# A change to a kernel

A Trainium2 kernel in raw Bass. Each change is traced through the code before it is run; then its result is given, and at the end why.

## The inputs

From the reference program:

~~~python
D_MODEL = 1024
BATCH = 1
SEQ = 256
DEPTH = 2
MEM_LEN = 256
N_EVEN = (DEPTH + 1) // 2
N_ODD = DEPTH // 2
D_FF = 2816
NORM_EPS = 1e-6
ATTN_BLOCK = 128
RET_HEADS = 4
RET_DK = 128
RET_DV = 128
RET_CHUNK = 128
RET_ROPE_BASE = 10000.0
SSM_HEADS = 8
SSM_HEAD_DIM = 64
SSM_D_INNER = SSM_HEADS * SSM_HEAD_DIM
SSM_D_STATE = 64
SSM_GROUPS = 2
SSM_CONV = 4
SSM_CHUNK = 128
SSM_CONV_DIM = SSM_D_INNER + 2 * SSM_GROUPS * SSM_D_STATE
EVEN_SPLITS = (RET_HEADS * RET_DK, RET_HEADS * RET_DK, RET_HEADS * RET_DV, RET_HEADS * RET_DV, SSM_D_INNER, SSM_CONV_DIM, SSM_HEADS)
EVEN_IN = sum(EVEN_SPLITS)
EVEN_MIX = RET_HEADS * RET_DV + SSM_D_INNER
NSA_HEADS = 8
NSA_KV_HEADS = 2
NSA_HEAD_DIM = 64
NSA_CMP_BLOCK = 32
NSA_CMP_STRIDE = 16
NSA_CMP_HIDDEN = 256
NSA_SEL_BLOCK = 64
NSA_TOPN = 16
NSA_WINDOW = 512
NSA_SEL_QBLOCK = 64
NSA_FORCE_SCORE = 1e6
SWA_HEADS = 8
SWA_KV_HEADS = 2
SWA_HEAD_DIM = 64
SWA_WINDOW = 128
ODD_IN = sum(ODD_SPLITS)
XATTN_HEADS = 4
~~~

The reference program's inputs, by name, type and shape:

~~~text
x: float32 [1, 256, 1024]
mem: float32 [1, 256, 1024]
norm_w: float32 [2, 4, 1024]
final_norm_w: float32 [1024]
mem_norm_w: float32 [1024]
ffn_w_gate: float32 [2, 2, 1024, 2816]
ffn_w_up: float32 [2, 2, 1024, 2816]
ffn_w_down: float32 [2, 2, 2816, 1024]
xattn_wq: float32 [2, 1024, 1024]
xattn_wkv: float32 [2, 1024, 2048]
xattn_wo: float32 [2, 1024, 1024]
even_w_in: float32 [1, 1024, 3336]
even_w_out: float32 [1, 1024, 1024]
ssm_conv_w: float32 [1, 4, 768]
ssm_conv_b: float32 [1, 768]
ssm_dt_bias: float32 [1, 8]
ssm_a_log: float32 [1, 8]
ssm_d: float32 [1, 8]
ssm_norm_w: float32 [1, 512]
odd_w_in: float32 [1, 1024, 2072]
odd_w_out: float32 [1, 1024, 1024]
nsa_cmp_pe: float32 [1, 2, 32, 64]
nsa_cmp_w1: float32 [1, 2, 2048, 256]
nsa_cmp_w2: float32 [1, 2, 256, 64]
swa_sinks: float32 [1, 8]
~~~

## The kernel

This version passes the check below. Parts that the changes do not touch are left out, as marked.

~~~python
from contextlib import ExitStack
import numpy as np
import concourse.bass as bass
from concourse import mybir
F32 = mybir.dt.float32
F32R = mybir.dt.float32r
BF16 = mybir.dt.bfloat16
ALU = mybir.AluOpType
ACT = mybir.ActivationFunctionType
AX = mybir.AxisListType
P = 128
SEQ, MEM, D = 256, 256, 1024
TT = SEQ // P
KT = D // P
DFF = 2816
CW = 256
FJ = DFF // CW
CHUNK = KT * CW
EPS = 1e-6
RING = 3
BIG = 1e30
RET_H, DK = 4, 128
# ... lines 23 to 26 left out
HD, NH = 64, 8
N_CMP, CMP_STRIDE, CMP_BLK = 15, 16, 32
# ... lines 29 to 57 left out
    scale = DK ** -0.5
# ... lines 59 to 78 left out
FFN_CHUNKS = 3 * FJ
# ... lines 80 to 88 left out
    for layer in range(2):
# ... lines 90 to 112 left out
def build(nc, d, out):
    at, n_chunks = chunk_plan()
    ctx = ExitStack()
    with ctx:
        def sb(name, shape, dt=F32):
            return ctx.enter_context(nc.sbuf_tensor(name, shape, dt))
        def sem(name):
            return ctx.enter_context(nc.semaphore(name))
        ps = ctx.enter_context(nc.psum_tensor("ps", [P, 8, 512], F32))
        x = sb("x", [P, TT, D])
        xn = sb("xn", [P, TT, D])
        hT = sb("hT", [P, KT, 2, SEQ], F32R)
        hT_hi, hT_lo = hT[:, :, 0, :], hT[:, :, 1, :]
        memT_hi = sb("memT_hi", [P, KT, MEM], F32R)
        memT_lo = sb("memT_lo", [P, KT, MEM], F32R)
        raw = sb("raw", [P, RING, CHUNK])
        w_hi = sb("w_hi", [P, RING, CHUNK], F32R)
        w_lo = sb("w_lo", [P, RING, CHUNK], F32R)
        xk = sb("xk", [P, KT, MEM])
        xv = sb("xv", [P, TT, D])
        norm_w = sb("norm_w_rows", [P, D])
        consts = sb("consts", [P, CONST_W])
        masks_f = xk[:, 0:3, :].rearrange("p a b -> p (a b)")
        masks = sb("masks", [P, MASK_W], BF16)
        msum = sb("msum", [P, 4])
# ... lines 138 to 143 stand in the diff
        small_w_lo = sb("small_w_lo", [P, SMALL_W], F32R)
        conv_w = sb("conv_w", [P, CONV_W, XT])
        conv_b = sb("conv_b", [P, XT])
        head_rows = sb("head_rows", [P, 4, SSM_H])
# ... lines 148 to 154 left out
        def part(at_, shape):
            size = int(np.prod(shape))
            assert at_ + size <= ARENA, (at_, shape)
            v = arena[:, at_:at_ + size]
            if len(shape) == 1:
                return v
            names = "abcde"[:len(shape)]
            sizes = {k: s for k, s in zip(names[1:], shape[1:])}
            return v.rearrange(f"p ({' '.join(names)}) -> p {' '.join(names)}", **sizes)
# ... lines 164 to 174 left out
        ident = const("ident")
        mem_rows = xv[:, :, :]
        raw_in = [sem(f"raw_in{i}") for i in range(RING)]
        hi_done = sem("hi_done")
        lo_done = sem("lo_done")
        chunks_used = sem("chunks_used")
        small_in = sem("small_in")
        x_in = [sem(f"x_in{t}") for t in range(TT)]
        ident_in = sem("ident_in")
        mem_in = sem("mem_in")
        norm_w_in = sem("norm_w_in")
        out_sent = sem("out_sent")
        consts_made = sem("consts_made")
        small_w_set = sem("small_w_set")
        row_done = sem("row_done")
        smalls_split = sem("smalls_split")
        neg_half_set = sem("neg_half_set")
        sq_done = sem("sq_done")
        rstd_done = sem("rstd_done")
        xn_done = sem("xn_done")
        transposed = sem("transposed")
# ... lines 196 to 202 stand in the diff
        gu_hi_done = sem("gu_hi_done")
        gu_done = sem("gu_done")
        oT_hi_done = sem("oT_hi_done")
        oT_done = sem("oT_done")
        kv_read = sem("kv_read")
        act_step, dve_step, pool_step = sem("act_step"), sem("dve_step"), sem("pool_step")
# ... lines 209 to 218 stand in the diff
            kind = name[0]
            if kind == "even":
# ... lines 221 to 238 left out
            if kind == "wq":
                return [(("k", CW), w_view(d["xattn_wq"][layer][:, i * CW:(i + 1) * CW]))]
            src = d["xattn_wo"][layer] if kind == "wo" else d["even_w_out" if layer == 0 else "odd_w_out"][0]
            return [(("k", D), src[2 * P * i:2 * P * (i + 1), :].rearrange("(k p) c -> p k c", p=P))]
# ... lines 243 to 248 stand in the diff
            slot = n % RING
            if n in named and named[n][0] == "odd" and named[n][1][0] == "q":
                src = raw[:, slot, :].rearrange("p (k g i c) -> p k g i c", g=2, i=2, c=HD)
                hi, lo = (w[:, slot, :].rearrange("p (k i g c) -> p k i g c", g=2, i=2, c=HD) for w in (w_hi, w_lo))
                return [(hi[:, :, i, :, :], lo[:, :, i, :, :], src[:, :, :, i, :]) for i in range(2)]
            return [(w_hi[:, slot, :], w_lo[:, slot, :], raw[:, slot, :])]
        def slot_k(n, width):
            return raw[:, n % RING, :].rearrange("p (k c) -> p k c", c=width)
        g_act = part(0, [512])
# ... lines 258 to 263 stand in the diff
            xpad = part(0, [XT, SEQ + 3])
            ld = xk[:, :, :].rearrange("p k c -> p (k c)").rearrange("p (t h s) -> p t h s", t=TT, h=SSM_H)
# ... lines 266 to 364 left out
        def small_loads():
            rows = [d["ssm_dt_bias"][0], d["ssm_a_log"][0], d["ssm_d"][0], d["swa_sinks"][0]]
            w_in = {"dt": d["even_w_in"][0][:, EVEN_IN - SSM_H:EVEN_IN], "gate": d["odd_w_in"][0][:, 1280:1304]}
            loads = [(consts[:, P:], d["consts"][:, P:]), (masks_f, d["masks"]),
                     (small_w[:, DT_AT:GATE_AT].rearrange("p (k c) -> p k c", k=KT), w_view(w_in["dt"])),
                     (small_w[:, GATE_AT:GATE_AT + KT * 3 * NH].rearrange("p (k c) -> p k c", k=KT),
                      w_view(w_in["gate"])),
                     (w2[:, 0, :, :], d["nsa_cmp_w2"][0, 0].rearrange("(t p) c -> p t c", p=P)),
                     (w2[:, 1, :, :], d["nsa_cmp_w2"][0, 1].rearrange("(t p) c -> p t c", p=P)),
                     (ssm_nw[:, :], d["ssm_norm_w"][0].partition_broadcast(P))]
            loads += [(head_rows[:, i, :], r.partition_broadcast(P)) for i, r in enumerate(rows)]
            return loads
        def strided_loads():
            loads = [(conv_b[:, :], d["ssm_conv_b"][0].rearrange("(t p) -> p t", p=P))]
            loads += [(conv_w[:, w, :], d["ssm_conv_w"][0, w].rearrange("(t p) -> p t", p=P))
                      for w in range(CONV_W)]
            loads += [(pe_pairs[:, kv, :], d["nsa_cmp_pe"][0, kv].rearrange("(i r) c -> (r c) i", r=2))
                      for kv in range(2)]
            return loads
        SMALL = 16 * (len(small_loads()) + len(strided_loads()))
        @block.sync
        def _(sp):
            def load(n, dst_view, src):
                if n >= RING:
                    sp.wait_ge(lo_done, n - RING + 1)
                sp.dma_start(dst_view, src).then_inc(raw_in[n % RING], 16)
            def named_chunks(first, last):
                for n in range(first, last):
                    if n >= RING:
                        sp.wait_ge(lo_done, n - RING + 1)
                    for (kind, arg), src in pieces_of(named[n]):
                        dst = slot_k(n, arg) if kind == "k" else slot_k(n, CW)[:, :, arg:arg + P]
                        sp.dma_start(dst, src).then_inc(raw_in[n % RING], 16)
            def ffn(layer, which, first=False):
                base = at["ffn", layer, which]
# ... lines 400 to 423 stand in the diff
            for t in range(TT):
                sp.dma_start(x[:, t, :], d["x"][0, t * P:(t + 1) * P, :]).then_inc(x_in[t], 16)
            ffn(0, 0, first=True)
            named_chunks(at["ffn", 0, 0] + FFN_CHUNKS, at["ffn", 0, 1])
            ffn(0, 1)
            named_chunks(at["ffn", 0, 1] + FFN_CHUNKS, at["ffn", 1, 0])
            ffn(1, 0)
            named_chunks(at["ffn", 1, 0] + FFN_CHUNKS, at["ffn", 1, 1])
# ... lines 432 to 438 stand in the diff
        @block.scalar
        def _(act):
            made, steps = [0], [0]
            def step(ins):
                steps[0] += 1
                ins.then_inc(act_step, 1)
                act.wait_ge(act_step, steps[0])
            def hi_upto(limit):
                for n in range(made[0], min(limit, n_chunks)):
                    act.wait_ge(raw_in[n % RING], landed(n))
                    if n >= RING:
                        act.wait_ge(chunks_used, n - RING + 1)
                    for hi, _, src in parts_of(n):
                        ins = nc.scalar.activation(hi, src, ACT.Copy)
                    ins.then_inc(hi_done, 1)
                    made[0] = n + 1
            def squares(v, src, ready, ahead=0, tiles=(0, 1)):
                for t in tiles:
                    if t:
                        hi_upto(ahead)
                    for h in range(2):
                        ready(t, h)
                        squared = ps[:, 2 * t + h, :] if v != 1 else mem_squares[:, t, h, :]
                        nc.scalar.activation(squared, src[:, t, h * 512:(h + 1) * 512], ACT.Square,
                                             scale=D ** -0.5, accum_out=msum[:, 2 * t + h:2 * t + h + 1])\
                          .then_inc(sq_done, 1)
            def evac_hi(w, dst, tiles=(0, 1)):
                for t in tiles:
# ... lines 467 to 474 stand in the diff
                    if v == 0:
# ... lines 476 to 487 stand in the diff
            def kv_chunk(layer, i):
                act.wait_ge(chunks_used, at["kv", layer, i] + 1)
                pv = ps[:, KV_BANK[layer][i], :].rearrange("p (a c) -> p a c", a=2)
                dst = xk[:, 2 * i:2 * i + 2, :] if i < 4 else xv[:, :, (i - 4) * CW:(i - 3) * CW]
                nc.scalar.activation(dst, pv, ACT.Copy).then_inc(kv_read, 1)
                hi_upto(at["kv", layer, i] + 4)
            def ffn(layer, which):
                f, base = 2 * layer + which, at["ffn", layer, which]
                def gate_out(j, used):
                    act.wait_ge(chunks_used, used)
                    if not isinstance(j, int) or j + f:
# ... lines 499 to 505 stand in the diff
                def up_out(j, used):
                    act.wait_ge(chunks_used, used)
                    if not isinstance(j, int) or j + f:
                        act.wait_ge(up_read, j + f * FJ)
                    nc.scalar.activation(up_lo, ps[:, 2:4, SEQ:], ACT.Copy).then_inc(up_copied, 1)
                def hidden(count, dst):
                    act.wait_ge(mult_done, count)
                    nc.scalar.activation(dst, gu.rearrange("p (k c) -> p k c", k=2),
                                         ACT.Copy).then_inc(gu_hi_done, 1)
                def turn(j, between=lambda c: None):
                    def split(m):
                        act.wait_ge(raw_in[m % RING], (j - 1) * 16 + landed(m))
                        act.wait_ge(chunks_used, (j - 1) * 3 + (m - RING + 1))
                        nc.scalar.activation(w_hi[:, m % RING, :], raw[:, m % RING, :], ACT.Copy).then_inc(hi_done, 1)
                    gate_out(j, j * 3 + base)
                    split(base + 2 + RING)
                    silu(j)
                    between(0)
                    up_out(j, j * 3 + (base + 1))
                    split(base + 3 + RING)
                    between(1)
                    act.wait_ge(chunks_used, j * 3 + (base + 2))
                    hidden(j + (f * FJ + 1), gu_hi)
                    split(base + 4 + RING)
# ... lines 530 to 545 stand in the diff
                silu(FJ - 1)
                up_out(FJ - 1, base + FFN_CHUNKS - 2)
                hidden((f + 1) * FJ, gu_hi_last)
# ... lines 549 to 551 left out
            def cross(layer):
                u = 4 * layer
                wq, wo = at["wq", layer, 0], at["wo", layer, 0]
# ... lines 555 to 805 left out
        def _(dve):
            made, steps, r = [0], [0], [0]
            V = nc.vector
            def step(ins):
                steps[0] += 1
                ins.then_inc(dve_step, 1)
                dve.wait_ge(dve_step, steps[0])
            def lo_upto(limit):
                for n in range(made[0], min(limit, n_chunks)):
                    dve.wait_ge(hi_done, n + 1)
                    for hi, lo, src in parts_of(n):
                        ins = V.tensor_tensor(lo, src, hi.bitcast(F32), ALU.subtract)
                    ins.then_inc(lo_done, 1)
# ... lines 819 to 855 stand in the diff
                    for h in range(2):
                        if t == 0 or h == 0:
                            dve.wait_ge(row_done, 3 * (r[0] - 1) + 2 * t + h + 1)
# ... lines 859 to 873 stand in the diff
                def product(j):
                    dve.wait_ge(silu_done, j + (f * FJ + 1))
                    dve.wait_ge(up_read, j + (f * FJ + 1))
                    if not isinstance(j, int) or j + f:
                        dve.wait_ge(gu_done, j + f * FJ)
                    V.tensor_tensor(gu, g_act, up.rearrange("p m c -> p (m c)"), ALU.mult).then_inc(mult_done, 1)
                def hidden_lo(j, hi, lo):
                    dve.wait_ge(gu_hi_done, j + (f * FJ + 1))
                    V.tensor_tensor(lo, gu.rearrange("p (k c) -> p k c", k=2), hi.bitcast(F32),
                                    ALU.subtract).then_inc(gu_done, 1)
                def turn(j, between=lambda c: None):
                    def split(m):
                        dve.wait_ge(hi_done, (j - 1) * 3 + (m + 1))
                        V.tensor_tensor(w_lo[:, m % RING, :], raw[:, m % RING, :],
                                        w_hi[:, m % RING, :].bitcast(F32), ALU.subtract).then_inc(lo_done, 1)
                    gate_sum(j)
                    split(base + 2 + RING)
                    between(0)
                    up_sum(j)
                    product(j)
                    split(base + 3 + RING)
                    between(1)
                    hidden_lo(j, gu_hi, gu_lo)
                    split(base + 4 + RING)
                    between(2)
                lo_upto(base + 3)
                gate_sum(0)
                lo_upto(base + 4)
                up_sum(0)
                product(0)
# ... lines 904 to 913 stand in the diff
                up_sum(FJ - 1)
                product(FJ - 1)
# ... lines 916 to 922 stand in the diff
                def maxima(h):
                    dve.wait_ge(xs_["s_mm"], u + h + 1)
                    V.tensor_reduce(cr.nmax[:, 2 * h:2 * h + 2], ps[:, 4 + h, :].rearrange("p (t c) -> p t c", t=2),
                                    axis=AX.X, op=ALU.max, negate=True).then_inc(xs_["nmax"], 1)
                def probabilities(h):
                    dve.wait_ge(xs_["p_exp"], 2 * (u + h + 1))
                    step(V.reciprocal(cr.fac[:, 2 * h:2 * h + 2], cr.rs[:, 2 * h:2 * h + 2]))
                    V.tensor_tensor(cr.p[:, h, :, :], cr.p[:, h, :, :],
                                    cr.fac[:, 2 * h:2 * h + 2].unsqueeze(2).to_broadcast([P, 2, MEM]),
                                    ALU.mult).then_inc(xs_["p_done"], 1)
# ... lines 933 to 936 left out
                    probabilities(h - 1)
                probabilities(XH - 1)
# ... lines 939 to 945 stand in the diff
                if i:
                    dve.wait_ge(es["rot_done"], i)
                pair = ps[:, e % 3, :].rearrange("p (t h i two) -> p t h i two", t=TT, h=2, two=2)
                cosr, sinr = const("cos", TT, 64), const("sin", TT, 64)
                for t in range(TT):
                    c, s = (v[:, t, :].unsqueeze(1).to_broadcast([P, 2, 64]) for v in (cosr, sinr))
                    for r, (which, table) in enumerate(((0, c), (1, s), (0, s), (1, c))):
                        ins = V.tensor_tensor(ev.rot[r][:, t, :, :],
                                              pair[:, t, :, :, which], table, ALU.mult)
                ins.then_inc(es["rot_read"], 1)
# ... lines 956 to 1155 left out
            def compress_in():
                dve.wait_ge(os_["pick_mm"], 1)
                for kv in range(2):
                    pairs = ps[:, 4, kv * 256:(kv + 1) * 256].rearrange("p (g n i) -> p g n i", g=2, i=8)
                    for half in range(2):
                        for g in range(2):
                            ins = V.tensor_tensor(
# ... lines 1163 to 1166 left out
                ins.then_inc(os_["xc_done"], 1)
                dve.wait_ge(os_["xc_hi_done"], 1)
                V.tensor_tensor(od.xc_lo, od.xc.rearrange("p k i g n -> p (k i g n)"), od.xc_hi.bitcast(F32),
                                ALU.subtract).then_inc(os_["xc_lo_done"], 1)
            def mem_rows_done(c):
                if c < 2:
                    norm_rows(1, tiles=(c,))
                else:
# ... lines 1175 to 1181 stand in the diff
            even()
# ... lines 1183 to 1191 stand in the diff
            odd()
# ... lines 1193 to 1199 stand in the diff
        def _(pool):
            G = nc.gpsimd
            steps = [0]
            def step(ins):
                steps[0] += 1
# ... lines 1205 to 1214 stand in the diff
                return G.tensor_tensor(dst, tmp, neg_half[:, 0:width], ALU.pow)
            def norm(v):
                for t in range(TT):
                    pool.wait_ge(sq_done, 4 * v + 2 * t + 2)
                    step(G.tensor_scalar(msq[:, t:t + 1], msum[:, 2 * t:2 * t + 1], msum[:, 2 * t + 1:2 * t + 2], EPS,
# ... lines 1220 to 1227 stand in the diff
                for i in range(4):
                    pool.wait_ge(es["rot_read"], i + 1)
                    a, b, c, e = ev.rot
                    dst = ev.q_rot if i < 2 else ev.k_rot
                    for t in range(TT):
# ... lines 1233 to 1235 left out
                        ins = G.tensor_tensor(dst[:, t, hs, 1, :], r[2], r[3], ALU.add)
                    ins.then_inc(es["rot_done"], 1)
# ... lines 1238 to 1246 left out
                G.tensor_tensor(ev.xh[:, 1], ev.xh[:, 1],
                                head_rows[:, 2, :].unsqueeze(2).to_broadcast([P, SSM_H, HP]),
                                ALU.mult).then_inc(es["dx_done"], 1)
# ... lines 1250 to 1253 left out
            def seg_weights(t):
                pool.wait_ge(es["conv_done"], 3)
                pool.wait_ge(es["dta_done"], 1)
# ... lines 1257 to 1263 stand in the diff
            norm(0)
            norm(1)
            pool.wait_ge(small_in, SMALL)
            norm(2)
            even()
            for v in range(3, 10):
                norm(v)
                if v == norm_no(1, 1):
                    pool.wait_ge(hT_done, 4 * SETS["norm", 1, 1] + 4)
                    G.memset(od.kcT, 0.0)
                    G.memset(od.xc_hi_wide[:, 960:].bitcast(F32), 0.0)
                    G.memset(od.xc_lo_wide[:, 960:].bitcast(F32), 0.0).then_inc(os_["zeros_set"], 1)
        @block.tensor
        def _(pe):
            mm = nc.tensor.matmul
# ... lines 1279 to 1282 left out
            def cols(w, n, k, width, lo, hi):
                return w[:, n % RING, k * width + lo:k * width + hi]
            def to_features(n, dst, a_hi, a_lo, tiles=(0, 1), col0=0):
                for m in tiles:
                    lo, hi = col0 + m * P, col0 + (m + 1) * P
                    for k in range(KT):
                        last = product3(dst[:, m * SEQ:(m + 1) * SEQ],
# ... lines 1290 to 1302 stand in the diff
                for t in tiles:
                    ts = slice(t * P, (t + 1) * P)
                    for k in range(KT):
# ... lines 1306 to 1309 left out
            def down(n, a_hi, a_lo, first, final, last_bank=None):
                for t in range(TT):
                    ts = slice(t * P, (t + 1) * P)
                    for h in range(2):
                        if last_bank and t and h:
                            last_bank()
                        for k in range(2):
                            last = product3(ps[:, 4 + 2 * t + h, :], a_hi[:, k, ts], a_lo[:, k, ts],
                                            cols(w_hi, n, k, D, h * 512, (h + 1) * 512),
                                            cols(w_lo, n, k, D, h * 512, (h + 1) * 512),
                                            first and k == 0, final and k == 1)
                        if final and 2 * t + h < 3:
                            last.then_inc(row_done, 1)
# ... lines 1323 to 1355 stand in the diff
                    last = product3(ps[:, 3, 0:SEQ], small_w_hi[:, c0:c0 + P], small_w_lo[:, c0:c0 + P],
                                    hT_hi[:, k, :], hT_lo[:, k, :], k == 0, k == KT - 1)
# ... lines 1358 to 1364 left out
            def ffn(layer, which):
                f, base = 2 * layer + which, at["ffn", layer, which]
# ... lines 1367 to 1384 stand in the diff
                    hidden_down(j + f * FJ, n + 2, first, False)
                turn(1, True)
                with pe.Fori(2, FJ) as j:
# ... lines 1388 to 1727 left out
            def values(r):
# ... lines 1729 to 1737 left out
                for h in range(4):
                    out_ps = ps[64 * (h % 2):64 * (h % 2) + 64, bank, (h // 2) * SEQ:(h // 2 + 1) * SEQ]
                    first = True
                    for w in units:
# ... lines 1742 to 1747 left out
                        first = False
                    if a == 1:
# ... lines 1750 to 1755 stand in the diff
            pe.wait_ge(smalls_split, 1)
            even()
# ... lines 1758 to 1787 left out
~~~

## The check

Each version is built for the chip and then run in the instruction-level simulator with its race detector on. The run must end, and the outputs must be finite and agree with the reference within bounds. A version can fail by a data race, a semaphore race, a deadlock, NaN or inf, wrong values, a read of memory that it has not written, or a refusal by the build. The simulator fills memory that was never written with NaN and refuses most reads of bytes that still belong to an earlier tile. The race detector takes semaphore waits and drains, with what follows from them, as order. Queue order serves between TensorE's matmuls and transposes, except in the row-tile case below; on another engine it does not order a compute instruction's write after an earlier compute instruction's read, whatever the distance. It also counts as data races, when nothing orders them, two engines on one PSUM bank and 32-partition quadrant, reads included; two matmuls from different row tiles of one tiling mode into one bank and quadrant; and two Pool instructions in which different Q7 cores both read or both write the same 16 partitions, the cores being counted from each operand's start partition. A wait on an engine's compute instruction covers its earlier compute instructions. Most reads of SBUF or PSUM bytes last written under another tensor's name are refused, padding included.

## Change 1, to the kernel above

~~~diff
--- before.py
+++ after.py
@@ -138,6 +138,8 @@
         msq = sb("msq", [P, 16])
         rstd = sb("rstd", [P, 2])
         neg_half = sb("neg_half", [P, 8])
+        half_rstd = sb("half_rstd", [P, 2])
+        norm_cols = sb("norm_cols", [P, 2 * 4 * KT])
         DT_AT, GATE_AT, SMALL_W = 0, KT * SSM_H, KT * SSM_H + KT * 3 * NH + 120
         small_w = xk[:, :, :].rearrange("p k c -> p (k c)")[:, 1024:1024 + SMALL_W]
         small_w_hi = sb("small_w_hi", [P, SMALL_W], F32R)
@@ -196,7 +198,10 @@
         hT_hi_done = sem("hT_hi_done")
         hT_done = sem("hT_done")
         x_added = sem("x_added")
-        gate_copied, gate_read = sem("gate_copied"), sem("gate_read")
+        gate_copied, gate_read, gate_scaled = sem("gate_copied"), sem("gate_read"), sem("gate_scaled")
+        norm_flat_in, norm_cols_mm, norm_cols_done = sem("norm_flat_in"), sem("norm_cols_mm"), sem("norm_cols_done")
+        first_half_done, cols_hi_done, half_done = sem("first_half_done"), sem("cols_hi_done"), sem("half_done")
+        row_mm, row_read = sem("row_mm"), sem("row_read")
         up_copied, up_read = sem("up_copied"), sem("up_read")
         silu_done = sem("silu_done")
         mult_done = sem("mult_done")
@@ -209,10 +214,16 @@
         SETS = {("norm", 0, 0): 0, "mem": 1, ("norm", 0, 1): 2, "mix0": 3, ("norm", 0, 2): 4,
                 ("norm", 0, 3): 5, ("norm", 1, 0): 6, ("norm", 1, 1): 7, ("norm", 1, 2): 8,
                 ("norm", 1, 3): 9}
-        def row_bank(w, t, kh):
-            return 2 * t + kh
         def norm_no(layer, i):
             return 1 + 4 * layer + i if layer or i else 0
+        ROWS = {v: i for i, v in enumerate((1, 2, 3, 6, 7, 9))}
+        HI_SETS = {w: i for i, w in enumerate((SETS["mem"], SETS["norm", 0, 1], SETS["mix0"], SETS["norm", 0, 2],
+                                               SETS["norm", 1, 1], SETS["norm", 1, 2]))}
+        def block_order(w):
+            return [(0, 0), (1, 0), (0, 1), (1, 1)] if w == 0 else [(0, 0), (0, 1), (1, 0), (1, 1)]
+        def norm_col(v, k):
+            c = (v - 1 if v else 0) * KT + k
+            return norm_cols[:, c:c + 1]
         def w_view(ap):
             return ap.rearrange("(k p) c -> p k c", p=P)
         def pieces_of(name):
@@ -243,6 +254,7 @@
         order = sorted((v, k) for k, v in at.items() if k[0] != "ffn")
         named = {v: k for v, k in order}
         pieces = [len(pieces_of(named[n])) if n in named else 1 for n in range(n_chunks)]
+        pieces[0] = 2
         def landed(n):
             return 16 * sum(pieces[m] for m in range(n % RING, n + 1, RING))
         def parts_of(n):
@@ -258,6 +270,8 @@
         gu = part(512, [512])
         gate_lo, gate, up_lo, up = (part(1024 + 512 * i, [2, SEQ]) for i in range(4))
         mem_squares = part(3072, [TT, 2, 512])
+        rstd_row = part(6144, [SEQ])
+        norm_flat = part(6400, [P])[0:2 * 4 * KT, :]
         gu_hi, gu_lo, gu_hi_last, gu_lo_last = (
             arena_r[:, i * 512:(i + 1) * 512].rearrange("p (k c) -> p k c", k=2) for i in range(4))
         class Even:
@@ -400,24 +414,36 @@
                 gate, up = (d[w][layer, which].rearrange("(k p) (j c) -> j p k c", p=P, c=CW)
                             for w in ("ffn_w_gate", "ffn_w_up"))
                 down = d["ffn_w_down"][layer, which].rearrange("(j k p) c -> j p k c", k=2, p=P)
-                load(base, slot_k(base, CW), gate[0])
+                if first:
+                    for kh in range(2):
+                        ks = slice(4 * kh, 4 * kh + 4)
+                        sp.dma_start(slot_k(base, CW)[:, ks, :], gate[0][:, ks, :]).then_inc(raw_in[0], 16)
+                else:
+                    load(base, slot_k(base, CW), gate[0])
                 load(base + 1, slot_k(base + 1, CW), up[0])
                 def turn(j):
                     for c, (w, width, row) in enumerate(((gate, CW, j + 1), (up, CW, j + 1), (down, D, j))):
                         n = base + 2 + c
-                        if not (first and isinstance(j, int) and c == 0):
+                        if not (first and isinstance(j, int) and j == 0 and c == 0):
                             sp.wait_ge(lo_done, j * 3 + (n - RING + 1))
-                        sp.dma_start(slot_k(n, width), w[bass.ds(row, 1)].rearrange("a p k c -> (a p) k c"))\
+                        sp.dma_start(slot_k(n, width),
+                                     w[bass.ds(row, 1)].rearrange("a p k c -> (a p) k c"))\
                           .then_inc(raw_in[n % RING], 16)
                 if first:
                     turn(0)
+                    turn(1)
                     sp.dma_start(mem_rows, d["mem"][0].rearrange("(t p) c -> p t c", p=P)).then_inc(mem_in, 16)
-                    for dst, src in small_loads():
-                        sp.dma_start(dst, src).then_inc(small_in, 16)
-                    with nc.allow_non_contiguous_dma(reason="a few KB of per-channel columns"):
-                        for dst, src in strided_loads():
+                    tables = small_loads()
+                    for j in range(2, 6):
+                        turn(j)
+                        for dst, src in tables[3 * (j - 2):3 * (j - 1)]:
                             sp.dma_start(dst, src).then_inc(small_in, 16)
-                with sp.Fori(1 if first else 0, FJ - 1) as j:
+                    for j, (a, b) in ((6, (0, 4)), (7, (4, 7))):
+                        turn(j)
+                        with nc.allow_non_contiguous_dma(reason="a few KB of per-channel columns"):
+                            for dst, src in strided_loads()[a:b]:
+                                sp.dma_start(dst, src).then_inc(small_in, 16)
+                with sp.Fori(8 if first else 0, FJ - 1) as j:
                     turn(j)
                 n = base + FFN_CHUNKS - 1
                 load(n, slot_k(n, D), down[FJ - 1])
@@ -432,7 +458,7 @@
             ffn(1, 1)
             for t in range(TT):
                 for h in range(2):
-                    sp.wait_ge(xn_done, 4 * 9 + 2 * t + h + 1)
+                    sp.wait_ge(xn_done, 4 * ROWS[9] + 2 * t + h + 1)
                     hs = slice(h * 512, (h + 1) * 512)
                     sp.dma_start(out[0, t * P:(t + 1) * P, hs], xn[:, t, hs]).then_inc(out_sent, 16)
             sp.wait_ge(out_sent, 2 * 16 * TT)
@@ -467,8 +493,15 @@
                     for kh in range(2):
                         act.wait_ge(transposed, 4 * w + 2 * t + kh + 1)
                         nc.scalar.activation(dst[:, 4 * kh:4 * kh + 4, t * P:(t + 1) * P],
-                                             ps[:, row_bank(w, t, kh), :].rearrange("p (k c) -> p k c", c=P),
+                                             ps[:, 2 * t + kh, :].rearrange("p (k c) -> p k c", c=P),
                                              ACT.Copy).then_inc(hT_hi_done, 1)
+            def weighted_hi(v, w, blocks):
+                for t, kh in blocks:
+                    act.wait_ge(transposed, 4 * w + block_order(w).index((t, kh)) + 1)
+                    for k in range(4):
+                        nc.scalar.activation(hT_hi[:, 4 * kh + k, t * P:(t + 1) * P],
+                                             ps[:, 2 * t + kh, k * P:(k + 1) * P], ACT.Copy,
+                                             scale=norm_col(v, 4 * kh + k)).then_inc(cols_hi_done, 1)
             def norm(layer, i, ahead=0):
                 v = norm_no(layer, i)
                 def ready(t, h):
@@ -476,12 +509,25 @@
                         act.wait_ge(x_in[t], 16)
                     else:
                         act.wait_ge(x_added, 4 * (v - 2) + 2 * t + h + 1)
-                squares(v, x, ready, ahead)
                 if v == 0:
-                    evac_hi(0, hT_hi, tiles=(0,))
-                    hi_upto(1)
-                    evac_hi(0, hT_hi, tiles=(1,))
+                    act.wait_ge(norm_cols_mm, 1)
+                    nc.scalar.activation(norm_cols[:, :], ps[:, 4, 0:2 * 4 * KT], ACT.Copy).then_inc(norm_cols_done, 1)
+                    act.wait_ge(norm_cols_done, 1)
+                    weighted_hi(0, 0, block_order(0)[:2])
+                    act.wait_ge(raw_in[0], 16)
+                    nc.scalar.activation(w_hi[:, 0, 0:CHUNK // 2], raw[:, 0, 0:CHUNK // 2],
+                                         ACT.Copy).then_inc(first_half_done, 1)
+                    weighted_hi(0, 0, block_order(0)[2:])
+                    act.wait_ge(raw_in[0], landed(0))
+                    nc.scalar.activation(w_hi[:, 0, CHUNK // 2:], raw[:, 0, CHUNK // 2:], ACT.Copy).then_inc(hi_done, 1)
+                    made[0] = 1
+                    squares(0, x, ready)
+                elif i in (0, 3):
+                    w = SETS["norm", layer, i]
+                    weighted_hi(v, w, block_order(w))
+                    squares(v, x, ready)
                 else:
+                    squares(v, x, ready, ahead)
                     evac_hi(SETS["norm", layer, i], hT_hi)
                 if ("norm", layer, i) in FILL:
                     kv_chunk(*FILL["norm", layer, i])
@@ -499,7 +545,7 @@
                         act.wait_ge(gate_read, j + f * FJ)
                     nc.scalar.activation(gate_lo, ps[:, 0:2, SEQ:], ACT.Copy).then_inc(gate_copied, 1)
                 def silu(j):
-                    act.wait_ge(gate_read, j + (f * FJ + 1))
+                    act.wait_ge(gate_scaled, j + (f * FJ + 1))
                     if not isinstance(j, int) or j + f:
                         act.wait_ge(mult_done, j + f * FJ)
                     nc.scalar.activation(g_act, gate.rearrange("p m c -> p (m c)"), ACT.Silu).then_inc(silu_done, 1)
@@ -530,16 +576,23 @@
                     between(2)
                 hi_upto(base + 3)
                 gate_out(0, base + 1)
+                act.wait_ge(row_mm, f + 1)
+                nc.scalar.activation(rstd_row[:, :], ps[:, 3, 0:SEQ], ACT.Copy).then_inc(row_read, 1)
                 hi_upto(base + 4)
                 silu(0)
                 up_out(0, base + 2)
                 hi_upto(base + 5)
                 hidden(f * FJ + 1, gu_hi)
                 if f == 0:
-                    turn(1, lambda c: c and squares(1, mem_rows, lambda t, h: act.wait_ge(mem_in, 16), tiles=(c - 1,)))
-                    turn(2, small_tables)
-                with act.Fori(1 if f else 3, FJ - 1) as j:
-                    turn(j)
+                    for j in range(1, 4):
+                        turn(j)
+                    turn(4, lambda c: c and squares(1, mem_rows, lambda t, h: act.wait_ge(mem_in, 16), tiles=(c - 1,)))
+                    for j in range(5, 9):
+                        turn(j)
+                    turn(9, small_tables)
+                else:
+                    with act.Fori(1, FJ - 1) as j:
+                        turn(j)
                 made[0] = base + FFN_CHUNKS - 1
                 gate_out(FJ - 1, base + FFN_CHUNKS - 3)
                 hi_upto(base + FFN_CHUNKS)
@@ -819,37 +872,42 @@
                     made[0] = n + 1
             def norm_rows(v, ahead=0, tiles=(0, 1)):
                 src = mem_rows if v == 1 else x
-                dve.wait_ge(norm_w_in, 16 * (v + 1))
+                dve.wait_ge(norm_w_in, 16 * (ROWS[v] + 1))
                 for t in tiles:
                     if t:
                         lo_upto(ahead)
                     dve.wait_ge(rstd_done, 2 * v + t + 1)
-                    if v == 1 or v == 2:
-                        dve.wait_ge(transposed, 4 * (v - 1) + 2 * t + 2)
+                    if v == 2:
+                        dve.wait_ge(transposed, 4 * SETS["mem"] + 2 * t + 2)
                     for h in range(2):
                         hs = slice(h * 512, (h + 1) * 512)
                         V.scalar_tensor_tensor(xn[:, t, hs], src[:, t, hs], rstd[:, t:t + 1], norm_w[:, hs],
                                                ALU.mult, ALU.mult).then_inc(xn_done, 1)
+            def weighted_lo(v, w, f, blocks):
+                for t, kh in blocks:
+                    b = block_order(w).index((t, kh))
+                    for k in range(4):
+                        ks, ts = 4 * kh + k, slice(t * P, (t + 1) * P)
+                        dve.wait_ge(cols_hi_done, 16 * f + 4 * b + k + 1)
+                        ins = V.scalar_tensor_tensor(hT_lo[:, ks, ts], ps[:, 2 * t + kh, k * P:(k + 1) * P],
+                                                     norm_col(v, ks), hT_hi[:, ks, ts].bitcast(F32),
+                                                     ALU.mult, ALU.subtract)
+                    ins.then_inc(hT_done, 1)
             def evac_lo(w, hi, lo, tiles=(0, 1)):
                 for t in tiles:
                     for kh in range(2):
-                        dve.wait_ge(hT_hi_done, 4 * w + 2 * t + kh + 1)
+                        dve.wait_ge(hT_hi_done, 4 * HI_SETS[w] + 2 * t + kh + 1)
                         ks, ts = slice(4 * kh, 4 * kh + 4), slice(t * P, (t + 1) * P)
-                        V.tensor_tensor(lo[:, ks, ts], ps[:, row_bank(w, t, kh), :].rearrange("p (k c) -> p k c", c=P),
+                        V.tensor_tensor(lo[:, ks, ts], ps[:, 2 * t + kh, :].rearrange("p (k c) -> p k c", c=P),
                                         hi[:, ks, ts].bitcast(F32), ALU.subtract).then_inc(hT_done, 1)
             def norm(layer, i, ahead=0):
                 norm_rows(norm_no(layer, i), ahead)
-                if layer == 0 and i == 0:
-                    evac_lo(0, hT_hi, hT_lo, tiles=(0,))
-                    lo_upto(1)
-                    evac_lo(0, hT_hi, hT_lo, tiles=(1,))
-                else:
-                    evac_lo(SETS["norm", layer, i], hT_hi, hT_lo)
+                evac_lo(SETS["norm", layer, i], hT_hi, hT_lo)
             def oT_lo(count, k0, bank):
                 dve.wait_ge(oT_hi_done, count)
                 V.tensor_tensor(hT_lo[:, k0:k0 + 2, :], ps[:, bank, :].rearrange("p (a c) -> p a c", a=2),
                                 hT_hi[:, k0:k0 + 2, :].bitcast(F32), ALU.subtract).then_inc(oT_done, 1)
-            def add_residual(last_chunk, coef, norm=None):
+            def add_residual(last_chunk, coef, norm=None, next_ffn=None):
                 r[0] += 1
                 lo_upto(last_chunk + 2)
                 for t in range(TT):
@@ -859,15 +917,25 @@
                         else:
                             dve.wait_ge(chunks_used, last_chunk + 1)
                         xs = x[:, t, h * 512:(h + 1) * 512]
-                        V.scalar_tensor_tensor(xs, ps[:, 4 + 2 * t + h, :], coef, xs,
+                        by = coef if isinstance(coef, float) else coef[:, t:t + 1]
+                        V.scalar_tensor_tensor(xs, ps[:, 4 + 2 * t + h, :], by, xs,
                                                ALU.mult, ALU.add).then_inc(x_added, 1)
                         if t == 0 and h == 0 and norm in FILL:
                             lo_upto(last_chunk + 3)
+                        if next_ffn is not None and t + h:
+                            layer, i = norm[1], norm[2]
+                            blocks = {(0, 1): [(0, 0)], (1, 0): [(0, 1)], (1, 1): [(1, 0), (1, 1)]}[t, h]
+                            weighted_lo(norm_no(layer, i), SETS[norm], next_ffn, blocks)
             def ffn(layer, which):
                 f, base = 2 * layer + which, at["ffn", layer, which]
                 def gate_sum(j):
                     dve.wait_ge(gate_copied, j + (f * FJ + 1))
                     V.tensor_tensor(gate, gate_lo, ps[:, 0:2, 0:SEQ], ALU.add).then_inc(gate_read, 1)
+                    if isinstance(j, int) and j == 0:
+                        dve.wait_ge(row_read, f + 1)
+                    dve.wait_ge(gate_read, j + (f * FJ + 1))
+                    V.tensor_tensor(gate, gate, rstd_row[:, :].unsqueeze(1).to_broadcast([P, 2, SEQ]),
+                                    ALU.mult).then_inc(gate_scaled, 1)
                 def up_sum(j):
                     dve.wait_ge(up_copied, j + (f * FJ + 1))
                     V.tensor_tensor(up, up_lo, ps[:, 2:4, 0:SEQ], ALU.add).then_inc(up_read, 1)
@@ -904,10 +972,15 @@
                 lo_upto(base + 5)
                 hidden_lo(0, gu_hi, gu_lo)
                 if f == 0:
-                    turn(1)
-                    turn(2, mem_rows_done)
-                with dve.Fori(1 if f else 3, FJ - 1) as j:
-                    turn(j)
+                    for j in range(1, 5):
+                        turn(j)
+                    turn(5, lambda c: c < 2 and mem_rows_done(c))
+                    for j in range(6, 9):
+                        turn(j)
+                    turn(9, lambda c: c == 2 and mem_rows_done(c))
+                else:
+                    with dve.Fori(1, FJ - 1) as j:
+                        turn(j)
                 made[0] = base + FFN_CHUNKS - 1
                 gate_sum(FJ - 1)
                 lo_upto(base + FFN_CHUNKS)
@@ -916,7 +989,9 @@
                 hidden_lo(FJ - 1, gu_hi_last, gu_lo_last)
                 if f == 0:
                     evac_lo(SETS["mem"], memT_hi, memT_lo)
-                add_residual(base + FFN_CHUNKS - 1, 0.5, ("norm", layer + which, 1 - which))
+                dve.wait_ge(half_done, 2 * f + 2)
+                add_residual(base + FFN_CHUNKS - 1, half_rstd, ("norm", layer + which, 1 - which),
+                             f + 1 if f == 1 else None)
             def cross(layer):
                 u = 4 * layer
                 wq, wo = at["wq", layer, 0], at["wo", layer, 0]
@@ -939,7 +1014,7 @@
                 lo_upto(wq + 6)
                 for h in range(XH):
                     oT_lo(OT_BASE[f"cross{layer}"] + h + 1, 2 * h, h)
-                add_residual(wo + 3, 1.0, ("norm", layer, 3))
+                add_residual(wo + 3, 1.0, ("norm", layer, 3), 2 * layer + 1)
             def rotate(e, i):
                 E = at["even", "x0"]
                 dve.wait_ge(chunks_used, E + e + 1)
@@ -1175,7 +1250,7 @@
                     dve.wait_ge(consts_made, 1)
                     V.tensor_tensor(small_w_lo[:, :], small_w, small_w_hi[:, :].bitcast(F32),
                                     ALU.subtract).then_inc(smalls_split, 1)
-            norm(0, 0)
+            weighted_lo(0, 0, 0, block_order(0))
             ffn(0, 0)
             norm(0, 1)
             lo_upto(at["even", "x0"] + 3)
@@ -1183,9 +1258,7 @@
             norm(0, 2, ahead=at["wq", 0, 0] + 1)
             lo_upto(at["wq", 0, 0] + 3)
             cross(0)
-            norm(0, 3)
             ffn(0, 1)
-            norm(1, 0)
             ffn(1, 0)
             norm(1, 1)
             lo_upto(at["odd", ODD_ORDER[0]] + 3)
@@ -1193,7 +1266,6 @@
             norm(1, 2, ahead=at["wq", 1, 0] + 1)
             lo_upto(at["wq", 1, 0] + 3)
             cross(1)
-            norm(1, 3)
             ffn(1, 1)
             norm_rows(9)
         @block.gpsimd
@@ -1205,10 +1277,10 @@
                 ins.then_inc(pool_step, 1)
                 pool.wait_ge(pool_step, steps[0])
             def load_norm_w(v):
-                if v:
-                    pool.wait_ge(xn_done, 4 * v)
+                if ROWS[v]:
+                    pool.wait_ge(xn_done, 4 * ROWS[v])
                 src = d["mem_norm_w"] if v == 1 else d["final_norm_w"] if v == 9 else \
-                    d["norm_w"][(v - 1) // 4, (v - 1) % 4] if v else d["norm_w"][0, 0]
+                    d["norm_w"][(v - 1) // 4, (v - 1) % 4]
                 pool.dma_start(norm_w[:, :], src.partition_broadcast(P)).then_inc(norm_w_in, 16)
             def inv_rms(dst, tmp, src, width, count):
                 step(G.tensor_scalar(tmp, src, 1.0 / count, EPS, ALU.mult, ALU.add))
@@ -1220,8 +1292,12 @@
                                          ALU.add, ALU.add))
                     G.tensor_tensor(rstd[:, t:t + 1], msq[:, t:t + 1], neg_half[:, 0:1],
                                     ALU.pow).then_inc(rstd_done, 1)
-                if v < 9:
-                    load_norm_w(v + 1)
+                if v in (0, 4, 5, 8):
+                    pool.wait_ge(rstd_done, 2 * v + 2)
+                    G.tensor_scalar(half_rstd[:, :], rstd[:, :], 0.5, None, ALU.mult).then_inc(half_done, 2)
+                later = [u for u in ROWS if ROWS[u] == sum(r <= v for r in ROWS)]
+                if later and (v == 0 or v in ROWS):
+                    load_norm_w(later[0])
             def even():
                 pool.wait_ge(x_added, 4)
                 G.memset(ev.xpad[:, :, 0:CONV_W - 1], 0.0).then_inc(es["xpad_zero"], 1)
@@ -1257,7 +1333,7 @@
                 for h in range(SSM_H):
                     G.tensor_scalar(ev.ld[:, t, h, :], const("after"),
                                     ev.dta[:, 8 * t + h:8 * t + h + 1], None, ALU.mult).then_inc(es["ld_done"], 1)
-            load_norm_w(0)
+            pool.dma_start(norm_flat[:, :], d["norm_w"].rearrange("l i (k p) -> (l i k) p", p=P)).then_inc(norm_flat_in, 16)
             G.memset(neg_half[:, :], -0.5).then_inc(neg_half_set, 1)
             pool.wait_ge(neg_half_set, 1)
             G.memset(small_w[:, SMALL_W - 120:], 0.0).then_inc(small_w_set, 1)
@@ -1290,13 +1366,15 @@
                                         cols(w_hi, n, k, CW, lo, hi), cols(w_lo, n, k, CW, lo, hi),
                                         a_hi[:, k, :], a_lo[:, k, :], k == 0, k == KT - 1)
                 return last
-            def to_features_wide(n, bank0):
+            def wide_hi(n, bank0, tiles=(0, 1), ks=range(KT)):
+                for m in tiles:
+                    for k in ks:
+                        mm(ps[:, bank0 + m, :], cols(w_hi, n, k, CW, m * P, (m + 1) * P),
+                           hT[:, k, :, :].rearrange("p a c -> p (a c)"), start=k == 0, stop=False)
+            def wide_lo(n, bank0):
                 for m in range(2):
-                    lo, hi = m * P, (m + 1) * P
                     for k in range(KT):
-                        mm(ps[:, bank0 + m, :], cols(w_hi, n, k, CW, lo, hi),
-                           hT[:, k, :, :].rearrange("p a c -> p (a c)"), start=k == 0, stop=False)
-                        last = mm(ps[:, bank0 + m, SEQ:], cols(w_lo, n, k, CW, lo, hi), hT[:, k, 0, :],
+                        last = mm(ps[:, bank0 + m, SEQ:], cols(w_lo, n, k, CW, m * P, (m + 1) * P), hT[:, k, 0, :],
                                   start=False, stop=k == KT - 1)
                 return last
             def to_tokens(n, dst, width, a_hi, a_lo, col0=0, tiles=(0, 1)):
@@ -1323,33 +1401,39 @@
                 return last
             def used(ins):
                 return ins.then_inc(chunks_used, 1)
-            def transposes(w, ready, tiles=(0, 1)):
-                for t in tiles:
-                    for kh in range(2):
-                        ready(t, kh)
-                        for k in range(4):
-                            c = (4 * kh + k) * P
-                            last = nc.tensor.transpose(ps[:, row_bank(w, t, kh), k * P:(k + 1) * P],
-                                                       xn[:, t, c:c + P], ident)
-                        last.then_inc(transposed, 1)
+            def transposes(w, ready, src=xn):
+                for t, kh in block_order(w):
+                    ready(t, kh)
+                    for k in range(4):
+                        c = (4 * kh + k) * P
+                        last = nc.tensor.transpose(ps[:, 2 * t + kh, k * P:(k + 1) * P],
+                                                   src[:, t, c:c + P], ident)
+                    last.then_inc(transposed, 1)
             def mem_turned():
                 pe.wait_ge(gate_read, FJ)
                 pe.wait_ge(up_read, FJ)
-                transposes(SETS["mem"], lambda t, kh: pe.wait_ge(xn_done, 8))
+                transposes(SETS["mem"], lambda t, kh: pe.wait_ge(xn_done, 4 * ROWS[1] + 2 * t + kh + 1))
             def norm(v, key):
                 def ready(t, kh):
-                    pe.wait_ge(xn_done, 4 * v + 2 * t + kh + 1)
+                    if v in ROWS:
+                        pe.wait_ge(xn_done, 4 * ROWS[v] + 2 * t + kh + 1)
+                    elif v:
+                        pe.wait_ge(x_added, 4 * (v - 2) + 2 * t + kh + 1)
+                    else:
+                        pe.wait_ge(x_in[t], 16)
                     if v == 2:
                         pe.wait_ge(hT_done, 4 * SETS["mem"] + 2 * t + kh + 1)
+                src = xn if v in ROWS else x
                 if key in FILL:
                     layer, i = FILL[key]
                     pe.wait_ge(x_added, 4 * (v - 2) + 1)
                     kv_half(layer, i, 0)
-                    transposes(SETS[key], ready)
+                    transposes(SETS[key], ready, src)
                     used(kv_half(layer, i, 1))
                 else:
-                    transposes(SETS[key], ready)
-                pe.wait_ge(hT_done, 4 * SETS[key] + 4)
+                    transposes(SETS[key], ready, src)
+                if v in ROWS:
+                    pe.wait_ge(hT_done, 4 * SETS[key] + 4)
             def small_features(w0, width):
                 for k in range(KT):
                     c0 = w0 + k * width
@@ -1367,18 +1451,41 @@
                 def hidden_down(j, n, first, final):
                     pe.wait_ge(gu_done, j)
                     used(down(n, gu_hi_last if final else gu_hi, gu_lo_last if final else gu_lo, first, final))
+                w, v = SETS["norm", layer, 3 * which], norm_no(layer, 3 * which)
+                pe.wait_ge(hT_done, 4 * w + (3 if f else 2))
+                if f:
+                    pe.wait_ge(hi_done, base + 1)
+                else:
+                    pe.wait_ge(first_half_done, 1)
+                wide_hi(base, 0, ks=range(4))
+                pe.wait_ge(hT_done, 4 * w + 4)
+                pe.wait_ge(hi_done, base + 1)
+                wide_hi(base, 0, ks=range(4, KT))
                 pe.wait_ge(lo_done, base + 1)
-                used(to_features_wide(base, 0))
+                used(wide_lo(base, 0))
+                pe.wait_ge(rstd_done, 2 * v + 2)
+                for t in range(TT):
+                    last = mm(ps[:, 3, t * P:(t + 1) * P], rstd[:, t:t + 1].to_broadcast([P, P]), ident,
+                              start=True, stop=True)
+                last.then_inc(row_mm, 1)
+                pe.wait_ge(hi_done, base + 2)
+                wide_hi(base + 1, 2, tiles=(0,))
+                pe.wait_ge(row_read, f + 1)
+                wide_hi(base + 1, 2, tiles=(1,))
                 pe.wait_ge(lo_done, base + 2)
-                used(to_features_wide(base + 1, 2))
+                used(wide_lo(base + 1, 2))
                 def turn(j, first):
                     n = base + 2
                     pe.wait_ge(gate_read, j + f * FJ)
+                    pe.wait_ge(hi_done, j * 3 + (n + 1 - 3))
+                    wide_hi(n, 0)
                     pe.wait_ge(lo_done, j * 3 + (n + 1 - 3))
-                    used(to_features_wide(n, 0))
+                    used(wide_lo(n, 0))
                     pe.wait_ge(up_read, j + f * FJ)
+                    pe.wait_ge(hi_done, j * 3 + (n + 2 - 3))
+                    wide_hi(n + 1, 2)
                     pe.wait_ge(lo_done, j * 3 + (n + 2 - 3))
-                    used(to_features_wide(n + 1, 2))
+                    used(wide_lo(n + 1, 2))
                     pe.wait_ge(lo_done, j * 3 + (n + 3 - 3))
                     if first and 0 < f < 3:
                         pe.wait_ge(kv_read, 8 + f)
@@ -1750,6 +1857,9 @@
                         last = mm(out_ps, od.vc[0:N_CMP, g, :], od.pcT[0:N_CMP, 4 * g + h, :], start=False, stop=True)
                 last.then_inc(os_["pv_mm"], 1)
             pe.wait_ge(ident_in, 16)
+            pe.wait_ge(norm_flat_in, 16)
+            nc.tensor.transpose(ps[:, 4, 0:2 * 4 * KT], norm_flat[:, :], ident[0:2 * 4 * KT, 0:2 * 4 * KT])\
+              .then_inc(norm_cols_mm, 1)
             norm(0, ("norm", 0, 0))
             ffn(0, 0)
             norm(2, ("norm", 0, 1))
~~~

### Trace

1. Hunks in order.
- `half_rstd` [P,2] and `norm_cols` [P,64] are added in SBUF; semaphores `gate_scaled`, `norm_cols_mm`, `first_half_done`, `cols_hi_done`, `half_done`, `row_mm`, `row_read` and others are new.
- `row_bank` goes; `ROWS`, `HI_SETS`, `block_order`, `norm_col` come in. `pieces[0] = 2`. `rstd_row` and `norm_flat` are placed in the arena.
- SP: chunk 0 is loaded in two halves; table loads are spread over turns 2 to 7; the loop starts at 8 or 0.
- ACT: `weighted_hi` is new, and `norm` runs `squares` after it for i in (0, 3). Row 0 of the ffn copies `rstd_row` from bank 3.
- DVE: `weighted_lo`, `gate_scaled`, `half_rstd` as the residual factor, `next_ffn` interleaving.
- Pool: `half_rstd`, a shorter chain of `load_norm_w`, a load of `norm_flat`.
- PE: `to_features_wide` is split into `wide_hi` and `wide_lo`; transposes may read `x`; the row matmul uses bank 3; a start transpose uses bank 4.

2. Do the renumbered counts agree? `ROWS` maps 1,2,3,6,7,9 to 0..5. `load_norm_w` after v=0: the sum over keys is 0, so u=1 loads. After v=1, u=2; after 3, u=6; after 7, u=9; after 9, none. `norm_w_in` is awaited at 16*(ROWS+1), one DMA each. The output waits `4 * ROWS[9] + ...`, up to 24, and the six norms in `ROWS` give 24. `HI_SETS` numbers mem, norm 01, mix0, norm 02, norm 11 and norm 12 as 0..5, the sets left to `evac_hi` in set order. These close.

3. Chunk 0: both halves increment `raw_in[0]` by 16. ACT takes the first half on `act.wait_ge(raw_in[0], 16)`. Two DMAs share this semaphore, and the Trainium skill's page "DMA: Bandwidth & Descriptors" warns that with two in flight on one semaphore a count of 16 can be made up of increments from both. So 16 does not prove that the first half has landed. This is a possible semaphore race; whether the check reports it is weighed at the end.

4. SP turns: for `first`, turns 0, 1, then 2..5 with `tables[3*(j-2):3*(j-1)]`, that is 0:12 over 11 loads, then 6 and 7 with strided 0:4 and 4:7 of seven, then the loop 8..9. Every load is issued once, so SMALL is met. ACT runs 1..3, 4, 5..8, 9 and then 10; DVE runs 1..4, 5, 6..8, 9 and then 10. The trips match.

5. `half_rstd`: Pool writes it at v=0,4,5,8 after `rstd_done` 2v+2; `half_done` reaches 2,4,6,8 against waits of 2f+2. An increment of 2 on a Pool instruction is unusual: the Trainium skill's quick reference gives 1 for compute semaphores, and nothing printed shows a builder check. The rewrite at v=4 follows `squares(4)`, which follows x_added 12, past the DVE reads for f=0. Pool's next write to `rstd` comes after a `step`, whose wait covers the earlier read of `rstd`.

6. `rstd_row`: the stationary is `rstd[:, t:t+1].to_broadcast([P, P])` and the moving operand `ident`, so out[m,n] = rstd[n]. It lands in bank 3, columns 0..255. ACT copies it out on `row_mm`, and the bank 3 half of `wide_hi` waits for `row_read`. Scaling the gate before Silu, and leaving the up factor to `half_rstd` on the residual, is right arithmetic.

7. Banks at the start of ffn(0,0). `block_order(0)` is (0,0), (1,0), (0,1), (1,1). PE writes `ps[:, 2 * t + kh, ...]`, so in issue order the banks are 0, 2, 1, 3. ACT reads banks 0 and 2 (`block_order(0)[:2]`), then makes the first half of `w_hi` with `first_half_done`, then reads banks 1 and 3. DVE `weighted_lo` reads 0, 2, 1, 3, with one `hT_done` each.

PE in ffn(0,0): `pe.wait_ge(hT_done, 4 * w + (3 if f else 2))` is hT_done ≥ 2, that is, DVE is done with banks 0 and 2. Then comes `first_half_done`, then `wide_hi(base, 0, ks=range(4))`. `tiles` defaults to (0, 1), so it writes `ps[:, 0, :]` and `ps[:, 1, :]`.

Bank 1 still holds block (t=0, kh=1). Is its reading over? It is the third block: ACT reads it only after issuing `first_half_done`, and DVE raises hT_done to 3 only after reading it. PE waits for neither. Its contents for k 4..7, token tile 0, can be overwritten with gate partial sums while ACT and DVE still read them. Nothing orders the pairs PE-write/ACT-read and PE-write/DVE-read on bank 1, all quadrants.

8. Does the same fault hit f ≥ 1? There the wait is 4w+3 with order 0, 1, 2, 3, so banks 0 and 1 have been read. That wait closes this form for f = 1, 2, 3.

9. `squares` after `weighted_hi`: `squared = ps[:, 2 * t + h, :] if v != 1 else mem_squares[...]`. It writes Square output to banks 0..3 as scratch. In the older order the transposes waited for `xn_done`, which followed `sq_done`, so the scratch came first. Now `ready` waits only for `x_in[t]` or `x_added`. ACT writes banks 0..3 once its own evacuation is issued, with no wait on hT_done, while DVE `weighted_lo` may still read them. PE's `wide_hi(base, 0)` writes banks 0 and 1 with no wait on `sq_done`; the first wait that follows `squares`, `rstd_done` 2v+2, stands after `used(wide_lo(base, 0))`. So ACT Square writes and PE gate sums share banks 0 and 1 unordered, at all four ffns. For v = 0 the clash with DVE on bank 3 is similar.

10. Remaining places. Start transpose: 64 rows of `norm_flat` into bank 4 with a 64x64 identity, waited by `norm_flat_in` and `ident_in`; legal. `scalar_tensor_tensor` in `weighted_lo` has one PSUM tensor input and one SBUF input; legal. `gate` is rewritten only after `gate_copied`, and that ACT instruction covers the earlier silu. The arena bound for 6400+128 depends on a left-out ARENA. SBUF growth is small. No cycle of waits shows: the `next_ffn` blocks wait on transposes whose `x_added` DVE has already raised.

11. Weighing. Steps 7 and 9 are missing orders on every schedule, on PSUM banks 0 to 3, early in the first ffn; wrong numbers could follow, but the race detector meets the unordered accesses first. The shared count of step 3 is a lesser, separate hazard that might be reported as a semaphore race. The build gives no printed reason to refuse. The forecast is a data race on PSUM.

Verdict before the run: it fails with a data race (chance of passing: 4 in 100).

### Result

The version failed with a data race.

~~~text
PsumBankConflict: PSUM bank conflict (core 0): DVE READ(ps) and the earlier Activation READ(ps) both use PSUM bank 0, partitions 0-31, and nothing orders them: the earlier instruction is Activation instruction #6 and engine DVE is only synchronized with Activation instructions through #3.
Prior Instruction I-430 : ACT Activation out=[dt.float32r@hT_set+1536:[[4096, 128], [1, 128]]] in=[dt.float32@ps_set+384:[[4096, 128], [1, 128]], 0, dt.float32@norm_cols_set+3:[[64, 128], [1, 1]], 0] func=ActivationFunctionType.Copy  update:S[cols_hi_done]++1
Current Instruction I-1689 : DVE TensorScalarPtr wait:S[cols_hi_done]>=1 out=[dt.float32r@hT_set+256:[[4096, 128], [1, 128]]] in=[dt.float32@ps_set:[[4096, 128], [1, 128]], dt.float32@norm_cols_set:[[64, 128], [1, 1]], dt.float32@hT_set:[[4096, 128], [1, 128]]] op0=AluOpType.mult reverse0=False op1=AluOpType.subtract reverse1=False apply_transpose=False is_tensor_scalar_addr=False is_scalar_tensor_tensor=True is_tensor_tensor_scan=False negate_second_output=False 
~~~

## Trying a fix

The message: DVE's first `weighted_lo` read of `ps` bank 0 waits `cols_hi_done` >= 1, while Activation instruction #6, `scale` column 3 of that block, still reads bank 0; DVE is ordered only through #3, the k = 0 copy. `weighted_hi` makes four reads of each bank, but the wait `16 * f + 4 * b + k + 1` counts them one at a time. The repair must count all four before DVE's first read. Three further slips need mending: bank 1 overwritten after two blocks (step 7), `squares` scratch in live banks 0 to 3 (step 9; `mem_squares` is free during an ffn), and `raw_in[0]` >= 16 shared by two unordered DMAs (step 3), whose uncounted increment follows neither the wait nor the counted increments.

~~~diff
--- before.py
+++ after.py
@@ -203,4 +203,5 @@
         first_half_done, cols_hi_done, half_done = sem("first_half_done"), sem("cols_hi_done"), sem("half_done")
         row_mm, row_read = sem("row_mm"), sem("row_read")
+        first_half_in = sem("first_half_in")
         up_copied, up_read = sem("up_copied"), sem("up_read")
         silu_done = sem("silu_done")
@@ -255,5 +256,4 @@
         named = {v: k for v, k in order}
         pieces = [len(pieces_of(named[n])) if n in named else 1 for n in range(n_chunks)]
-        pieces[0] = 2
         def landed(n):
             return 16 * sum(pieces[m] for m in range(n % RING, n + 1, RING))
@@ -418,5 +418,6 @@
                     for kh in range(2):
                         ks = slice(4 * kh, 4 * kh + 4)
-                        sp.dma_start(slot_k(base, CW)[:, ks, :], gate[0][:, ks, :]).then_inc(raw_in[0], 16)
+                        sp.dma_start(slot_k(base, CW)[:, ks, :],
+                                     gate[0][:, ks, :]).then_inc(raw_in[0] if kh else first_half_in, 16)
                 else:
                     load(base, slot_k(base, CW), gate[0])
@@ -485,5 +486,5 @@
                     for h in range(2):
                         ready(t, h)
-                        squared = ps[:, 2 * t + h, :] if v != 1 else mem_squares[:, t, h, :]
+                        squared = ps[:, 2 * t + h, :] if v in ROWS and v != 1 else mem_squares[:, t, h, :]
                         nc.scalar.activation(squared, src[:, t, h * 512:(h + 1) * 512], ACT.Square,
                                              scale=D ** -0.5, accum_out=msum[:, 2 * t + h:2 * t + h + 1])\
@@ -515,5 +516,5 @@
                     act.wait_ge(norm_cols_done, 1)
                     weighted_hi(0, 0, block_order(0)[:2])
-                    act.wait_ge(raw_in[0], 16)
+                    act.wait_ge(first_half_in, 16)
                     nc.scalar.activation(w_hi[:, 0, 0:CHUNK // 2], raw[:, 0, 0:CHUNK // 2],
                                          ACT.Copy).then_inc(first_half_done, 1)
@@ -889,5 +890,5 @@
                     for k in range(4):
                         ks, ts = 4 * kh + k, slice(t * P, (t + 1) * P)
-                        dve.wait_ge(cols_hi_done, 16 * f + 4 * b + k + 1)
+                        dve.wait_ge(cols_hi_done, 16 * f + 4 * b + 4)
                         ins = V.scalar_tensor_tensor(hT_lo[:, ks, ts], ps[:, 2 * t + kh, k * P:(k + 1) * P],
                                                      norm_col(v, ks), hT_hi[:, ks, ts].bitcast(F32),
@@ -1458,5 +1459,7 @@
                 else:
                     pe.wait_ge(first_half_done, 1)
-                wide_hi(base, 0, ks=range(4))
+                wide_hi(base, 0, tiles=(0,), ks=range(4))
+                pe.wait_ge(hT_done, 4 * w + 3)
+                wide_hi(base, 0, tiles=(1,), ks=range(4))
                 pe.wait_ge(hT_done, 4 * w + 4)
                 pe.wait_ge(hi_done, base + 1)
~~~

DVE now starts a bank after ACT's fourth read of it; PE fills bank 0 after two blocks and bank 1 after three; the squares leave PSUM at v = 0, 4, 5, 8; each half of chunk 0 has its own semaphore, and `landed(0)` is 16 again. No new wait closes a cycle. The remaining risk is arena use by the left-out cross tiles, which the awaited `x_added` counts likely close, or another hidden race. A pass is more likely than not. Chance of passing: 72 in 100.

The patched version passed the check.

The pass bears out the cause: ACT and DVE no longer read a block's bank at the same time, an overlap that was never safe. The wait, repeated four times, could stand once before the k loop. The hunks for steps 3, 7 and 9 were not tested alone, and nothing ran on a chip. "Free during an ffn" is false: `squares(1, mem_rows, ...)` fills `mem_squares` in ffn(0, 0). The argument for its safety after the cross layers rests on left-out lines; the run reported no race there.

## Why change 1 failed

The deciding rule is the check's: two engines on one PSUM bank and quadrant conflict when nothing orders them, reads included, though the columns differ. Before the change `evac_lo` was safe: one ACT instruction evacuated the whole bank before `hT_hi_done`.

A chip would be exposed too: the Trainium skill's PSUM page measured ScalarE read with VectorE read on one bank and quadrant, disjoint columns included, raising `PSUM_COLLISION` with wrong data.

The trace in hindsight. The outcome was reached by causes other than the reported one: steps 7 and 9 blamed PE and Square writes, and no step tested the `k + 1` wait. Step 11's forecast, a data race on PSUM, came true, but on another pair than the ones it expected.

Step 7's gap holds in the code: `hT_done` 2 frees banks 0 and 2, not bank 1. In the patched version PE waits for the third block before it writes bank 1. Step 9's scratch clash is gone, since `mem_squares` holds the squares for v = 0, 4, 5 and 8; its "at all four ffns" rests on left-out calls. Step 3's shared count is a true semaphore race, because the second half's increment is ordered neither after the wait nor after the first half's increments; `first_half_in` splits it. None of the three was reported in a run.

To carry over. When two engines access one PSUM bank and 32-partition quadrant, reads included, check that every access of the one is ordered, in either direction, against every access of the other. If one engine's evacuation is cut into several instructions, a wait for the column that is needed leaves its later reads of the bank unordered.
